# A change to a kernel

A Trainium2 kernel in raw Bass. Each change is traced through the code before it is run; then its result is given, and at the end why.

## The inputs

From the reference program:

~~~python
D_MODEL = 1024
BATCH = 1
SEQ = 256
DEPTH = 1
RET_HEADS = 8
RET_HEAD_DIM = 64
RET_WIDTH = RET_HEADS * RET_HEAD_DIM
RET_CHUNK = 128
MLA_HEADS = 8
MLA_NOPE_DIM = 64
MLA_ROPE_DIM = 32
MLA_V_DIM = 64
MLA_Q_RANK = 256
MLA_KV_RANK = 128
MLA_WIDTH = MLA_HEADS * MLA_V_DIM
MIX_WIDTH = RET_WIDTH + MLA_WIDTH
IN_WIDTH = 4 * RET_WIDTH + MLA_Q_RANK + MLA_KV_RANK + MLA_ROPE_DIM
D_FF = 2816
CONV_WIDTH = 3
Q_BLOCK = 128
ROPE_BASE = 10000.0
EPS = 1e-6
ATTN_GROUPS = ((128, 1), (512, 4), (2048, 16))
ATTN_HEADS_PER_GROUP = 8
ATTN_HEAD_DIM = 64
ATTN_BLOCK = 128
N_ATTN_HEADS = len(ATTN_GROUPS) * ATTN_HEADS_PER_GROUP
ATTN_QKV_WIDTH = 3 * N_ATTN_HEADS * ATTN_HEAD_DIM
ATTN_OUT = ATTN_HEADS_PER_GROUP * ATTN_HEAD_DIM
GLA_HEADS = 4
GLA_DK = D_MODEL // 2
GLA_DV = D_MODEL
GLA_HK = GLA_DK // GLA_HEADS
GLA_HV = GLA_DV // GLA_HEADS
GLA_GATE_RANK = 16
GLA_TAU = 16.0
GLA_CHUNK = 64
D_FF_2 = 4 * D_MODEL
N_BRANCHES = 2
D_IN = sum(_IN_SIZES)
def setup_inputs(seed=0):
    out = dict(first_inputs(seed))
    for name, value in second_inputs(seed + 1).items():
        if name != "x":
            out[name + "_2"] = value
    return out
def setup_inputs(seed=0):
    import zlib
    import numpy as np
    out = dict(_drawn_inputs(seed))
    spreads = {}
    factors = {'ret_gn_w': 5.306,
     'mla_q_norm_w': 8.0,
     'mla_kv_norm_w': 8.0,
     'ffn_norm_w': 3.346,
     'conv_b': 6.606,
     'norm1_g_2': 3.893,
     'attn_q_norm_g_2': 8.0,
     'attn_k_norm_g_2': 8.0,
     'gla_gate_bias_2': 4.11,
     'gla_out_norm_g_2': 8.0,
     'branch_gate_bias_2': 4.026,
     'norm2_g_2': 3.252}
    for name, (base, spread) in spreads.items():
        noise = np.random.default_rng([zlib.crc32(name.encode()), seed]).standard_normal(out[name].shape)
        drawn = base * np.exp(spread * noise) if base else spread * noise
        out[name] = __import__('jax').numpy.asarray(drawn.astype(out[name].dtype))
    for name, factor in factors.items():
        out[name] = (out[name] * factor).astype(out[name].dtype)
    return out
~~~

## The kernel

This version passes the check below. Parts that the changes do not touch are left out, as marked.

~~~python
from collections import namedtuple
from contextlib import ExitStack
import numpy as np
import concourse.bass as bass
from concourse import mybir
P = 128
F32 = mybir.dt.float32
F32R = mybir.dt.float32r
I32 = mybir.dt.int32
ALU = mybir.AluOpType
ACT = mybir.ActivationFunctionType
AX = mybir.AxisListType
TOKENS, D = 256, 1024
TT = TOKENS // P
# ... lines 15 to 18 left out
RH, RD = 8, 64
RW = RH * RD
MH, NOPE, PE_D, MV = 8, 64, 32, 64
# ... lines 22 to 54 left out
C_DIL = C_DECAY + RH * 3 * P
C_LEVEL = C_DIL + 8 * P
C_END = C_LEVEL + (LEVELS + 1) * P
def constants():
# ... lines 59 to 66 left out
    for h in range(RH):
        log_gamma = np.log1p(-(2.0 ** (-5.0 - h)))
        for n, shift in enumerate((0, P, 0)):
            d = shift + i[None, :] - i[:, None]
            at = C_DECAY + (3 * h + n) * P
            t[:, at:at + P] = np.where(d >= 0, np.exp(log_gamma * np.maximum(d, 0)), 0) * RD ** -0.5
    for a in range(TT):
        for block, (g, b) in enumerate(((0, 0), (0, 1), (1, a), (2, a))):
            d = 2 * i[:, None] + a - (2 * i[None, :] + b)
            ok = (d >= 0) & (d % DIL[g] == 0) & (d <= P * DIL[g])
            at = C_DIL + (4 * a + block) * P
# ... lines 78 to 138 left out
SEMAPHORES = (
    "x_in first_x0 first_x1 first_x2 first_x3 first_w0 first_w1 first_w2 first_w3 first_w4 first_w5 first_w6 first_x_hi first_w_hi first_w_lo slab2_half act_warm pe_warm ident_in pos_in consts_in vecs_in fw_in gate_up_in levels_in dil_in out_stored "
    "hi_done lo_done mm_done acc_free0 acc_free1 "
    "act_chain dve_chain pool_chain "
# ... lines 143 to 149 stand in the diff
    "gla_turned gla_qT gla_kT pa_done row_done row_taken gla_logits gla_z  gla_soft gla_diff "
    "gla_e gla_qe gla_level gla_taken gla_o gla_go gla_ssq gla_ready gate_free gate_done "
    "go_turned go_hi go_lo "
# ... lines 153 to 158 left out
def two_blocks_kernel(nc, w, consts, out):
    with ExitStack() as ctx:
        def sb(name, shape, dt=F32):
            return ctx.enter_context(nc.sbuf_tensor(name, shape, dt))
        bank = ctx.enter_context(nc.psum_tensor("bank", [P, 8, 512], F32))
# ... lines 164 to 169 left out
        ident = sb("ident", [P, P])
# ... lines 171 to 173 left out
        st = sb("stats", [P, 96])
# ... lines 175 to 177 left out
        acc_free = (s.acc_free0, s.acc_free1)
# ... lines 179 to 188 left out
        a_hi, a_lo = a_both[:, 0], a_both[:, 1]
        h2_both = a_both[:, :, 4:12]
        h2_hi, h2_lo = h2_both[:, 0], h2_both[:, 1]
        def area(at, *dims):
            n = 1
            for d in dims:
                n *= d
            v = arena[:, at:at + n]
            if len(dims) == 2:
                return v.rearrange("p (a b) -> p a b", b=dims[1])
            if len(dims) == 3:
                return v.rearrange("p (a b c) -> p a b c", b=dims[1], c=dims[2])
            if len(dims) == 4:
                return v.rearrange("p (a b c d) -> p a b c d", b=dims[1], c=dims[2], d=dims[3])
            return v
# ... lines 204 to 206 left out
        def flat(v):
            return v.rearrange("p a b -> p (a b)")
# ... lines 209 to 213 left out
        def pair(c, width=512):
            return bank[:, 2 * (c % 2):2 * (c % 2) + 2, 0:width]
        xn = area(0, TT, D)
        proj = area(4096, TT, 2464)
        causal = area(9024, 3 * P)
        decay = area(9408, RH, 3 * P)
        q_pe = area(12480, TT, MH, PE_D)
        ret_w = area(12992, RH, 3 * P)
        ret_out = area(12992, TT, RW)
        sT = area(16064, 2, 2, 3 * P)
        mqT = area(17600, MH // 2, TOKENS)
        mkT = area(18624, MH // 2, TOKENS)
        qpT = area(19648, 2, TOKENS)
        kpT = area(20160, 2, TOKENS)
        v_tok = area(20672, TT, MH * MV)
# ... lines 229 to 236 stand in the diff
        xT = area(17600 + KT, KT, TOKENS)
        r_row = area(2048, TOKENS)
        warm = area(4096, TOKENS)
# ... lines 240 to 286 left out
        def gate_slab(f):
            slot = (2 * M_PA + f) % RING
            narrow = raw[:, M_PA % RAW, f * 64:(f + 1) * 64].rearrange("p (k o c) -> p k o c", o=1, c=16)
            return (lambda t_: t_[:, slot, 0:512].rearrange("p (k r c) -> p k r c", r=8, c=16),
# ... lines 291 to 296 stand in the diff
        @block.sync
        def _(sp):
            def load_slab(slot, m, dst, src):
# ... lines 300 to 323 left out
            sp.dma_start(ident[:], consts[:, C_IDENT:C_IDENT + P]).then_inc(s.ident_in, 16)
# ... lines 325 to 328 left out
            sp.dma_start(decay, consts[:, C_DECAY:C_DIL].rearrange("p (h c) -> p h c", h=RH)).then_inc(s.consts_in, 16)
            sp.dma_start(gain_row, w.ffn_norm_row.rearrange("(o d) -> o d", o=1).to_broadcast([P, D])).then_inc(s.gain_in, 16)
# ... lines 331 to 350 left out
            sp.dma_start(fw, w.final_norm_w.rearrange("(o d) -> o d", o=1).to_broadcast([P, D])).then_inc(s.fw_in, 16)
# ... lines 352 to 375 left out
        @block.gpsimd
        def _(gp):
            steps = 0
            def link(ins):
                nonlocal steps
                steps += 1
                ins.then_inc(s.pool_chain, 1)
                gp.wait_ge(s.pool_chain, steps)
# ... lines 384 to 394 left out
        @block.tensor
        def _(pe):
# ... lines 397 to 428 left out
            def chunk_rows(n, c, width, lhs, ready=None, halves=(0, 1, 2, 3), kn=2, free=None):
                if halves == LAST:
                    last_halves(n + 2, width, (4, 6), kn, lhs, [[(pair(c, width)[:, a], 0, width)] for a in range(TT)],
                                ready)
                    return
                for e in halves:
                    if e == 0:
                        pe.wait_ge(acc_free[c % 2], c // 2 if free is None else free)
                    half_rows(n + e, width, kn * e, kn, lhs, [[(pair(c, width)[:, a], 0, width)] for a in range(TT)],
# ... lines 438 to 477 left out
            def turn_x(src, added, banks=(4, 5, 6, 7)):
                for a in range(TT):
                    added(a)
                    for k in range(KT):
                        ins = turn(bank[:, banks[k // 2], k % 2 * TOKENS + a * P:k % 2 * TOKENS + (a + 1) * P],
# ... lines 483 to 485 left out
            def turn_tiles(count, src, done, banks=(4, 5, 6, 7), free=None):
                for k in range(count):
                    b = banks[k // 2]
                    if k % 2 == 0 and free:
                        free(k // 2)
                    for a in range(TT):
                        at = k % 2 * TOKENS + a * P
                        ins = turn(bank[:, b, at:at + P], src(a, k))
                    if k % 2 == 1 or k == count - 1:
                        ins.then_inc(done, 1)
            h, al = (h_hi, h_lo), (a_hi, a_lo)
# ... lines 497 to 501 left out
            for k in range(KT):
# ... lines 503 to 508 left out
                for a in range(TT):
                    ins = passes(pair(0, 416)[:, a], h_hi[:, k, a * P:(a + 1) * P], h_lo[:, k, a * P:(a + 1) * P],
# ... lines 511 to 517 left out
            turn_tiles(3, lambda a, k: proj[:, a, 2048 + k * P:2176 + k * P], s.latents_turned)
# ... lines 519 to 521 left out
            for a in range(TT):
                for k in range(2):
                    q = (10 + k) % RING
                    ins = passes(bank[:, 6, a * 256:(a + 1) * 256], a_hi[:, k, a * P:(a + 1) * P],
                                 a_lo[:, k, a * P:(a + 1) * P], w_hi[:, q, 512:768], w_lo[:, q, 512:768], k == 0, k == 1)
            ins.then_inc(s.uq_pe_done, 1)
            pe.wait_ge(s.acc_free1, 1)
            for j in range(MH // 2):
                for k in range(2):
                    q = (10 + k) % RING
                    ins = passes(bank[:, 2 + j // 2, j % 2 * TOKENS:(j % 2 + 1) * TOKENS], w_hi[:, q, j * P:(j + 1) * P],
                                 w_lo[:, q, j * P:(j + 1) * P], a_hi[:, k, :], a_lo[:, k, :], k == 0, k == 1)
            ins.then_inc(s.mm_done, 2)
            pe.wait_ge(s.lo_done, 13)
            for j in range(MH // 2):
                q = 12 % RING
                ins = passes(bank[:, 4 + j // 2, j % 2 * TOKENS:(j % 2 + 1) * TOKENS], w_hi[:, q, j * P:(j + 1) * P],
                             w_lo[:, q, j * P:(j + 1) * P], a_hi[:, 2, :], a_lo[:, 2, :], True, True)
            ins.then_inc(s.mm_done, 1)
            pe.wait_ge(s.acc_free1, 2)
# ... lines 542 to 545 left out
            for g in range(2):
                for a in range(TT):
                    turn(bank[:, 2, g * TOKENS + a * P:g * TOKENS + (a + 1) * P],
                         q_pe[:, a, 4 * g:4 * g + 4, :].rearrange("p h c -> p (h c)"))
            for o in range(2):
                for a in range(TT):
                    ins = turn(bank[:, 3, o * TOKENS + a * P:o * TOKENS + (a + 1) * P],
                               k_pe[:, a, o * PE_D:o * PE_D + P])
            ins.then_inc(s.mla_pe_turned, 1)
            def unit(n, u, k, c, lhs, first, last):
# ... lines 556 to 558 left out
                for a in range(TT):
                    ins = passes(out_bank(c, a) if c >= C_OUT else pair(c)[:, a], lhs[0][:, k, a * P:(a + 1) * P], lhs[1][:, k, a * P:(a + 1) * P],
# ... lines 561 to 564 left out
            def fill_units(count):
                for _ in range(count):
                    i = filled[0]
                    filled[0] += 1
                    if i == 0:
                        pe.wait_ge(s.mla_peT, 1)
                    if i == 8:
                        pe.wait_ge(s.acc_free0, 4)
                    unit(16 + i // 2, i % 2, i % 8, 7 + i // 8, h, i % 8 == 0, i % 8 == 7)
            def mla_score(j):
                if j == 0:
                    pe.wait_ge(s.mla_peT, 1)
                    pe.wait_ge(s.acc_free1, 3)
                else:
                    pe.wait_ge(s.mla_masked, 2 * j)
                for part in range(4):
                    for e in range(2):
                        b, rows = bank[:, 4 + e, :], slice(e * NOPE, (e + 1) * NOPE)
                        if part % 2 == 0:
                            q_, k_ = mqT[rows, j, :], mkT[rows, j, :]
                        else:
                            q_, k_ = qpT[rows, j // 2, :], kpT[rows, j % 2, :]
                        if part < 2:
                            ins = nc.tensor.matmul(b[:, 0:P], q_[:, 0:P], k_[:, 0:P], start=part == 0, stop=part == 1)
# ... lines 589 to 618 stand in the diff
                    pe.wait_ge(s.ret_kT, 1)
                else:
                    pe.wait_ge(s.ret_masked, 2 * j)
                for part in range(2):
                    for e in range(2):
                        r = e * RD
                        q_, k_ = rqT[r:r + RD, j, :], rkT[r:r + RD, j, :]
                        if part == 0:
                            nc.tensor.matmul(bank[:, 2 + e, 0:2 * P], k_[:, 0:P], q_, start=True, stop=True)
                        else:
                            ins = nc.tensor.matmul(bank[:, 2 + e, 2 * P:3 * P], k_[:, P:2 * P], q_[:, P:2 * P], start=True,
                                                   stop=True)
                ins.then_inc(s.ret_scores, 1)
# ... lines 632 to 662 stand in the diff
                pe.wait_ge(s.ret_masked, hd + 1)
                v = [proj[:, a, 1024 + hd * RD:1024 + (hd + 1) * RD] for a in range(TT)]
                o = [bank[:, 4 + hd // 4, a * 256 + hd % 4 * RD:a * 256 + (hd % 4 + 1) * RD] for a in range(TT)]
# ... lines 666 to 671 left out
                ins.then_inc(s.ret_o_head, 1)
            pe.wait_ge(s.acc_free0, 5)
            for i in range(8):
# ... lines 675 to 681 stand in the diff
                            ins = turn(bank[:, (6, 7, 4, 5)[k], a * P:(a + 1) * P], ret_out[:, a, k * P:(k + 1) * P])
                            if a == 1:
                                ins.then_inc(s.mixed_turned, 1)
# ... lines 685 to 688 left out
            def turn_half(a, half):
                pe.wait_ge(s.x_scaled, 2 * half + a + 1)
                for k in range(4 * half, 4 * half + 4):
                    ins = turn(bank[:, 4 + 2 * a + half, k % 4 * P:(k % 4 + 1) * P], xn[:, a, k * P:(k + 1) * P])
                ins.then_inc(s.x_turned, 1)
            pe.wait_ge(s.lo_done, 32)
            for a in range(TT):
                for k in range(4):
# ... lines 697 to 700 left out
                    ins = passes(out_bank(C_OUT + 1, a), a_hi[:, k, a * P:(a + 1) * P], a_lo[:, k, a * P:(a + 1) * P],
# ... lines 702 to 729 left out
            pe.wait_ge(s.acc_free1, 5)
# ... lines 731 to 735 left out
            for a in range(TT):
                ins = nc.tensor.matmul(bank[:, 3, a * P:(a + 1) * P], st[:, 2 + a:3 + a].to_broadcast([P, P]), ident[:],
# ... lines 738 to 759 left out
            def down_tile(a, n, at, final, parts=((0, (0, 1)), (1, (0, 1)))):
                for k, columns in parts:
# ... lines 762 to 764 left out
                    for acc, c0, c1 in [down_banks[a][b] for b in columns]:
                        ins = passes(acc, a_hi[:, at + k, a * P:(a + 1) * P], a_lo[:, at + k, a * P:(a + 1) * P],
# ... lines 767 to 772 left out
            def turn_tile(a):
                pe.wait_ge(s.x_tiles, 2 + a)
                for half in range(2):
                    for k in range(4):
                        ins = turn(bank[:, 4 * a + half, k * P:(k + 1) * P], x[:, a, (4 * half + k) * P:(4 * half + k + 1) * P])
# ... lines 778 to 787 left out
            pe.wait_ge(s.acc_free1, 5)
            for a in range(TT):
                for e in range(4):
# ... lines 791 to 797 left out
                    for k in range(2):
                        t = 2 * e + k
                        ins = passes(pair(C_GLA)[:, a], h_hi[:, t, a * P:(a + 1) * P], h_lo[:, t, a * P:(a + 1) * P],
# ... lines 801 to 804 left out
            pe.wait_ge(s.acc_free1, 6)
# ... lines 806 to 813 left out
            for a in range(TT):
                ins = nc.tensor.matmul(bank[:, 3, a * P:(a + 1) * P],
                                       st[:, 8 + a:9 + a].to_broadcast([P, P]), ident[:], start=True, stop=True)
            ins.then_inc(s.pa_done, 1)
            chunk_rows(n2 + 10, C_GLA + 3, 512, h, halves=(0, 1))
            pe.wait_ge(s.acc_free1, 7)
# ... lines 820 to 825 left out
            turn_tiles(4, lambda a, k: gqk[:, 0, a, k * P:(k + 1) * P], s.gla_turned, (4, 5))
# ... lines 827 to 829 left out
            turn_tiles(4, lambda a, k: gqk[:, 1, a, k * P:(k + 1) * P], s.gla_turned, (6, 7))
            chunk_rows(n2 + 14, C_GLA + 4, 512, h)
            pe.wait_ge(s.gla_qT, 1)
            for a in range(TT):
                ins = nc.tensor.matmul(bank[:, 4, a * P:(a + 1) * P],
                                       st[:, 8 + a:9 + a].to_broadcast([P, P]), ident[:], start=True, stop=True)
# ... lines 836 to 894 left out
            def fill(parts):
                for _ in range(parts):
# ... lines 897 to 899 left out
                    if part == 0:
                        pe.wait_ge(s.lo_done, n + 1)
                        if f == 0:
                            pe.wait_ge(s.acc_free1, 13)
# ... lines 904 to 987 left out
            pe.wait_ge(s.acc_free1, 15)
            turn_tiles(4, lambda a, k: x[:, a, k * P:(k + 1) * P], s.x_turned, (4, 5))
            pe.wait_ge(s.lo_done, 2 * M_OUT2 + 8)
            for a in range(TT):
                for k in range(4):
# ... lines 993 to 995 left out
                    ins = passes(pair(C_OUT2 + 1)[:, a], h_hi[:, 4 + k, a * P:(a + 1) * P], h_lo[:, 4 + k, a * P:(a + 1) * P],
# ... lines 997 to 1033 left out
        @block.scalar
        def _(act):
            chain = [0]
            def link(ins):
                chain[0] += 1
                ins.then_inc(s.act_chain, 1)
                act.wait_ge(s.act_chain, chain[0])
            def split_hi(n, size, cols, i=None):
# ... lines 1042 to 1052 left out
                nc.scalar.copy(dst, raw_half(m % RAW, half, size, cols)).then_inc(s.hi_done, 1)
            def hi(*ns, i=None):
                for n in ns:
                    _, size, cols = table[n // 2] if n // 2 in table else (None, HALF, ffn_columns(n // 2))
                    split_hi(n, size, cols, i)
            def evacuate(dst, src, c, mm, func=ACT.Copy, rms=None):
                act.wait_ge(s.mm_done, mm)
                if rms is None:
                    ins = nc.scalar.activation(dst, src, func)
                else:
                    for a in range(TT):
                        ins = nc.scalar.activation(dst[:, a], src[:, a], func, scale=st[:, rms + a:rms + a + 1])
                ins.then_inc(acc_free[c % 2], 1)
# ... lines 1066 to 1084 left out
            nc.scalar.copy(st[:, 95:96], st[:, 94:95])
            for k in range(KT):
# ... lines 1087 to 1092 left out
                nc.scalar.copy(w_hi[:, k // 2, k % 2 * 416:k % 2 * 416 + 416], first_slab(k)).then_inc(
# ... lines 1094 to 1096 left out
            for c, width, at in ((0, QR, 4), (QR, KVR, 6)):
                for a in range(TT):
                    ins = nc.scalar.activation(proj[:, a, 1024 + c:1024 + c + width], pair(0)[:, a, c:c + width], ACT.Square, scale=width ** -0.5,
# ... lines 1100 to 1106 left out
            for c, width, at in ((0, QR, 5), (QR, KVR, 7), (QR + KVR, PE_D, 3)):
                ins = nc.scalar.activation(proj[:, 1, 2048 + c:2048 + c + width], pair(0)[:, 1, c:c + width], ACT.Copy,
# ... lines 1109 to 1113 left out
            turned_hi(a_hi, 0, 3, s.latents_turned, 0,
                      lambda k: column("mla_q_norm_w", k) if k < 2 else column("mla_kv_norm_w"), s.latents_hi)
            evacuate(proj[:, :, 0:512], pair(1), 1, 8, rms=2)
            hi(12, 13)
            act.wait_ge(s.uq_pe_done, 1)
            nc.scalar.copy(q_pe.rearrange("p a h c -> p (a h c)"), bank[:, 6, :]).then_inc(s.acc_free1, 1)
# ... lines 1120 to 1122 left out
            nc.scalar.activation(flat(mqT), flat(bank[:, 2:4, :]), ACT.Copy, scale=-QK ** -0.5).then_inc(s.acc_free0, 1)
            hi(15)
            evacuate(flat(mkT), flat(bank[:, 4:6, :]), 5, 13)
            evacuate(v_tok, bank[:, 6:8, :], 6, 14)
            hi(16)
            act.wait_ge(s.mla_pe_turned, 1)
            nc.scalar.activation(flat(qpT), bank[:, 2, :], ACT.Copy, scale=-QK ** -0.5)
            nc.scalar.copy(flat(kpT), bank[:, 3, :]).then_inc(s.mla_peT, 1)
            hi(17, 18)
            def weights(j):
                for e in range(2):
                    hd = 2 * j + e
                    act.wait_ge(s.mla_masked, hd + 1)
                    for a in range(TT):
                        row = sT[:, j % 2, e, 0:P] if a == 0 else sT[:, j % 2, e, P:3 * P]
                        at = 2 * hd + a
# ... lines 1139 to 1189 stand in the diff
            act.wait_ge(s.ret_centred, 1)
            nc.scalar.activation(xn[:, :, 0:512], proj[:, :, 0:512], ACT.Square, scale=RD ** -0.5).then_inc(s.ret_sq, 1)
            hi(28, 29, 30)
            turned_hi(a_hi, 0, 4, s.mixed_turned, 0, lambda k: column("ret_gn_w", k), s.mixed_hi, (6, 7, 4, 5), True)
# ... lines 1194 to 1198 left out
            def ffn_hi(a, half):
                act.wait_ge(s.x_turned, 2 * half + a + 1)
                nc.scalar.copy(h_hi[:, 4 * half:4 * half + 4, a * P:(a + 1) * P],
# ... lines 1202 to 1212 left out
            act.wait_ge(s.acc_free1, 5)
# ... lines 1214 to 1217 left out
            nc.scalar.copy(rms_row, bank[:, 3, 0:TOKENS]).then_inc(s.ffn_row_in, 1)
            def scaled_hi(half):
                act.wait_ge(s.ffn_scaled, half + 1)
                nc.scalar.copy(h2_hi[:, 4 * half:4 * half + 4, :].rearrange("p k (a t) -> p a k t", a=TT),
# ... lines 1222 to 1233 left out
            def up_copy(e, v, mm):
                act.wait_ge(s.mm_done, mm)
                nc.scalar.copy(up1[:, v, e, :].rearrange("p (f t) -> p f t", f=2),
                               bank[:, 2 * v:2 * v + 2, TOKENS:2 * TOKENS]).then_inc(s.ffn_low, 1)
            def ff1_chunk(j, e, mm, split1, split2, split3):
# ... lines 1239 to 1251 left out
                nc.scalar.copy(flat(a_hi[:, 2 * e:2 * e + 2, :]), act1[:, e, :]).then_inc(s.act_hi_done, 1)
# ... lines 1253 to 1272 left out
            def act_hi(chunk, e, at):
                act.wait_ge(s.act_ready, chunk + 1)
                nc.scalar.copy(flat(a_hi[:, at:at + 2, :]), act1[:, e, :]).then_inc(s.act_hi_done, 1)
# ... lines 1276 to 1313 left out
            evacuate(gqk[:, 0], pair(C_GLA), C_GLA, n2 + 4, rms=8)
            act.wait_ge(raw_in[M_PA % RAW], 16 * (M_PA // RAW + (M_PA % RAW > 0)))
            for f in range(2):
                act.wait_ge(s.mm_done, n2 + 8 + f - RING + 1)
                wide, narrow = gate_slab(f)
                nc.scalar.copy(wide(w_hi), narrow).then_inc(s.hi_done, 1)
            hi(n2 + 10, n2 + 11)
            evacuate(gqk[:, 1], pair(C_GLA + 1), C_GLA + 1, n2 + 8, rms=8)
            def spread(o, half):
                k = slice(4 * half, 4 * half + 4)
                nc.scalar.copy(h2_both[:, o, k, :].rearrange("p k (o t) -> p k o t", o=TT),
# ... lines 1325 to 1385 left out
            for a in range(TT):
                act.wait_ge(s.gla_o, a + 1)
                nc.scalar.copy(go[:, a, :], flat(bank[:, 4 + 2 * a:6 + 2 * a, :])).then_inc(s.gla_go, 1)
# ... lines 1389 to 1404 left out
            def weights_back(u):
# ... lines 1406 to 1408 left out
                nc.scalar.copy(ppT[:, u % 2, :], bank[:, 6, :]).then_inc(s.att_pt, 1)
# ... lines 1410 to 1434 left out
            def mixed_hi(q):
                act.wait_ge(s.mix_ready, q + 1)
                nc.scalar.copy(flat(h_hi[:, 2 * q:2 * q + 2, :]), mix[:, 0, q % 2, :]).then_inc(s.mix_hi, 1)
# ... lines 1438 to 1468 left out
            def ff2_chunk(j, e, mm, split1, split2):
                act.wait_ge(s.mm_done, mm)
                nc.scalar.copy(up2[:, e, :].rearrange("p (f t) -> p f t", f=2),
# ... lines 1472 to 1474 left out
                nc.scalar.copy(flat(h_hi[:, 2 * e:2 * e + 2, :]), square2[:, e, :]).then_inc(s.up_hi, 1)
# ... lines 1476 to 1488 left out
        @block.vector
        def _(dve):
            chain = [0]
            def link(ins):
                chain[0] += 1
                ins.then_inc(s.dve_chain, 1)
                dve.wait_ge(s.dve_chain, chain[0])
            def lo(*ns, i=None):
                for n in ns:
                    _, size, cols = table[n // 2] if n // 2 in table else (None, HALF, ffn_columns(n // 2))
                    dve.wait_ge(s.hi_done, n + 1 if i is None else i * 12 + n + 1)
                    dst, h = w_lo[:, n % RING, 0:size], w_hi[:, n % RING, 0:size].bitcast(F32)
                    if cols:
                        dst = dst.rearrange("p (k c) -> p k c", c=cols // 2)
                        h = h.rearrange("p (k c) -> p k c", c=cols // 2)
                    nc.vector.tensor_tensor(dst, raw_half(n // 2 % RAW, n % 2, size, cols), h, ALU.subtract).then_inc(
                        s.lo_done, 1)
# ... lines 1506 to 1533 left out
            def rotate(t, heads, width, lane, a):
                half = width // 2
                x1, x2 = t[:, a, :, 0:half], t[:, a, :, half:width]
                cos, sin = [angle[:, f, a, lane:lane + half].rearrange("p (o f) -> p o f", o=1).to_broadcast(
                    [P, heads, half]) for f in range(2)]
                t1, t2 = [rope_tmp[:, f, 0:heads * half].rearrange("p (h f) -> p h f", f=half) for f in range(2)]
                nc.vector.tensor_tensor(t1, x1, sin, ALU.mult)
                nc.vector.tensor_tensor(t2, x2, sin, ALU.mult)
                nc.vector.tensor_tensor(x1, x1, cos, ALU.mult)
                link(nc.vector.tensor_tensor(x2, x2, cos, ALU.mult))
                nc.vector.tensor_tensor(x1, x1, t2, ALU.subtract)
                return nc.vector.tensor_tensor(x2, x2, t1, ALU.add)
# ... lines 1546 to 1593 left out
            for c, width, at in ((0, QR, 4), (QR, KVR, 6), (QR + KVR, PE_D, 2)):
                ins = nc.vector.tensor_scalar(proj[:, 0, 2048 + c:2048 + c + width], pair(0)[:, 0, c:c + width], st[:, at:at + 1],
# ... lines 1596 to 1599 left out
            turned_lo(a_lo, a_hi, 0, 3, s.latents_hi, 0,
# ... lines 1601 to 1603 left out
            key_pe = proj[:, :, 2432:2464].rearrange("p a (h c) -> p a h c", h=1)
            link(rotate(key_pe, 1, PE_D, 32, 0))
            link(rotate(key_pe, 1, PE_D, 32, 1))
            k_slots = k_pe.rearrange("p a (o c) -> p a o c", c=PE_D)
            nc.vector.memset(k_slots[:, :, 1::2, :], 0.0)
            nc.vector.tensor_copy(k_slots[:, :, 0::2, :], key_pe.to_broadcast([P, TT, 3, PE_D]))
            lo(12, 13)
            ret_q, ret_k = [proj[:, :, c:c + 512].rearrange("p a (h c) -> p a h c", c=RD) for c in (0, 512)]
            dve.wait_ge(s.acc_free1, 2)
            link(rotate(q_pe, MH, PE_D, 32, 0))
            rotate(q_pe, MH, PE_D, 32, 1).then_inc(s.mla_q_ready, 1)
            lo(14, 15)
            dve.wait_ge(s.mla_q_ready, 1)
            link(rotate(ret_q, RH, RD, 0, 0))
            lo(16)
            rotate(ret_q, RH, RD, 0, 1).then_inc(s.ret_roped, 1)
            lo(17)
            def masked_scores(j):
                dve.wait_ge(s.mla_scores, j + 1)
# ... lines 1623 to 1647 stand in the diff
                    if hd % 2 == 0:
                        dve.wait_ge(s.ret_scores, hd // 2 + 1)
                    nc.vector.tensor_tensor(ret_w[:, hd, :], bank[:, 2 + hd % 2, 0:3 * P], decay[:, hd, :],
# ... lines 1651 to 1686 stand in the diff
            summed = [bank[:, 4 + r, :].rearrange("p (a h c) -> p a h c", a=2, c=RD) for r in range(2)]
            for r in range(2):
                if r == 1:
# ... lines 1690 to 1693 left out
            link(nc.vector.tensor_scalar(st[:, 48:64], st[:, 48:64], -1.0 / RD, None, ALU.mult))
            for r in range(2):
                ins = nc.vector.tensor_tensor(oh[:, :, 4 * r:4 * r + 4, :], summed[r],
                                              mean[:, :, 4 * r:4 * r + 4].to_broadcast([P, TT, 4, RD]), ALU.add)
# ... lines 1698 to 1700 left out
            nc.vector.tensor_tensor(ret_out, proj[:, :, 0:512], proj[:, :, 1536:2048], ALU.mult)
            dve.wait_ge(s.ret_sq, 1)
            link(nc.vector.tensor_reduce(st[:, 64:80].rearrange("p (a h) -> p a h", a=2),
                                         xn[:, :, 0:512].rearrange("p a (h c) -> p a h c", c=RD), AX.X, ALU.add))
            inverse_root(st[:, 64:80])
            for a in range(TT):
                y = ret_out[:, a, :].rearrange("p (h c) -> p h c", c=RD)
                nc.vector.tensor_tensor(y, y, var[:, a].to_broadcast([P, RH, RD]), ALU.mult).then_inc(s.ret_y, 1)
            lo(28)
            turned_lo(a_lo, a_hi, 0, 4, s.mixed_hi, 0, lambda k: column("ret_gn_w", k), s.mixed_lo, (6, 7, 4, 5), True)
            lo(29, 30, 31)
            def add_chunk(c, first, mm):
                dve.wait_ge(s.mm_done, mm)
                xc = x[:, :, 512 * (c - first):512 * (c - first) + 512]
                nc.vector.tensor_tensor(xc, pair(c), xc, ALU.add).then_inc(acc_free[c % 2], 1)
            def add_tile(c, first, a, count, done):
                dve.wait_ge((s.tile_done, s.mm_done)[a], count)
                xc = x[:, a, 512 * (c - first):512 * (c - first) + 512]
                nc.vector.tensor_tensor(xc, out_bank(c, a) if first == C_OUT else pair(c)[:, a], xc, ALU.add).then_inc(done, 1)
# ... lines 1720 to 1740 left out
            add_tile(C_OUT + 1, C_OUT, 1, 32, s.acc_free1)
            dve.wait_ge(s.acc_free1, 5)
# ... lines 1743 to 1751 left out
            def rescale(half):
                nc.vector.tensor_tensor(scaled[:, half].rearrange("p a (k t) -> p a k t", t=P),
                                        bank[:, 4 + half:8:2].rearrange("p a (k t) -> p a k t", t=P),
                                        rows.to_broadcast([P, TT, 4, P]), ALU.mult).then_inc(s.ffn_scaled, 1)
# ... lines 1756 to 1761 left out
            def tap(j, row):
                return vec[:, 2 * j + row:2 * j + row + 1] if isinstance(j, int) else vec[:, bass.ds(j * 2 + row, 1)]
            def up_sum(j, e, v):
                if isinstance(j, int) and j < 2:
                    dve.wait_ge(s.mm_done, 2 * M_FF1 + 4 * j + 2 * v + 2)
                    nc.vector.tensor_tensor(up1[:, v, e, :].rearrange("p (f a t) -> p f a t", f=2, a=TT),
                                            bank[:, 2 * v:2 * v + 2, 0:TOKENS].rearrange("p f (a t) -> p f a t", a=TT),
                                            rms_row.rearrange("p (o a t) -> p o a t", o=1, a=TT).to_broadcast([P, 2, TT, P]),
# ... lines 1770 to 1787 left out
            def ff1_chunk(j, e, split1, split2, split3):
# ... lines 1789 to 1798 left out
                nc.vector.tensor_tensor(flat(a_lo[:, 2 * e:2 * e + 2, :]), act1[:, e, :],
                                        flat(a_hi[:, 2 * e:2 * e + 2, :]).bitcast(F32), ALU.subtract).then_inc(
# ... lines 1801 to 1821 left out
            def act_lo(chunk, e, at):
                dve.wait_ge(s.act_hi_done, chunk + 1)
                nc.vector.tensor_tensor(flat(a_lo[:, at:at + 2, :]), act1[:, e, :], flat(a_hi[:, at:at + 2, :]).bitcast(F32),
# ... lines 1825 to 1923 left out
            for t in range(3 * AG + 2):
                n = n2 + 18 + 4 * t
                if 1 <= t <= LEVELS + 1:
                    dve.wait_ge(s.gla_e, t)
                    nc.vector.tensor_tensor(flat(qe), flat(gqT), z, ALU.mult)
                    nc.vector.tensor_tensor(flat(ke), flat(gkT), z, ALU.mult).then_inc(s.gla_qe, 1)
# ... lines 1930 to 1951 left out
                if t == 1:
                    nc.vector.tensor_copy(flat(g_cross), bank[:, 4, :]).then_inc(s.gla_taken, 1)
# ... lines 1954 to 2021 left out
            def mixed(q, mm):
# ... lines 2023 to 2032 left out
                nc.vector.tensor_tensor(flat(h_lo[:, 2 * q:2 * q + 2, :]), mix[:, 0, q % 2, :],
                                        flat(h_hi[:, 2 * q:2 * q + 2, :]).bitcast(F32), ALU.subtract).then_inc(s.mix_lo, 1)
# ... lines 2035 to 2064 left out
            def ff2_chunk(j, e, split1, split2):
# ... lines 2066 to 2073 left out
                nc.vector.tensor_tensor(flat(h_lo[:, 2 * e:2 * e + 2, :]), square2[:, e, :],
                                        flat(h_hi[:, 2 * e:2 * e + 2, :]).bitcast(F32), ALU.subtract).then_inc(
# ... lines 2076 to 2121 left out
~~~

## The check

Each version is built for the chip and then run in the instruction-level simulator with its race detector on. The run must end, and the outputs must be finite and agree with the reference within bounds. A version can fail by a data race, a semaphore race, a deadlock, NaN or inf, wrong values, a read of memory that it has not written, or a refusal by the build. The simulator fills memory that was never written with NaN and refuses most reads of bytes that still belong to an earlier tile.

## Change 1, to the kernel above

~~~diff
--- before.py
+++ after.py
@@ -143,7 +143,7 @@
     "ssq inverse_rms gain_in ffn_rms ffn_row ffn_row_in ffn_scaled ffn_hi_done ffn_lo_done x_scaled x_turned h_hi_done h_lo_done h_spread x_added x_tiles tile_done "
     "trig_arg trig latent_scaled latents_turned latents_hi latents_lo "
     "uq_pe_done mla_q_ready mla_pe_turned mla_peT mla_scores mla_masked mla_exp "
-    "mla_turned mla_pt mla_inverse mla_pv mla_rows mla_o mla_hi mla_lo "
+    "mla_normed mla_turned mla_pt mla_pv mla_hi mla_lo "
     "ret_roped ret_q_turned ret_k_turned ret_qT ret_kT ret_scores ret_masked ret_o_head "
     "ret_centred ret_sq ret_y mixed_turned mixed_hi mixed_lo "
     "ffn_low ffn_summed taps tap1 gate_conv val_conv gate_silu act_ready act_hi_done act_lo_done "
@@ -229,8 +229,6 @@
         k_pe = area(25472, TT, 5 * PE_D)
         rqT = area(21696, RH // 2, TOKENS)
         rkT = area(22720, RH // 2, TOKENS)
-        mla_row = area(23744, TOKENS)
-        o_mla = area(24000, 2, TOKENS)
         pT = area(24512, 2, 3 * P)
         rope_tmp = area(0, 2, RH * RD // 2)
         gain0 = area(17600, KT)
@@ -291,6 +289,7 @@
                     narrow.to_broadcast([P, 4, 8, 16]))
         def out_bank(c, a):
             return bank[:, 2 * (c - C_OUT) + a, :]
+        mla_turns, mla_out = flat(bank[:, 6:8, :])[:, 0:6 * P], bank[:, 7, 2 * P:4 * P]
         def turn(dst, src, rows=P):
             return nc.tensor.transpose(dst, src, ident[0:rows, 0:rows])
         block = ctx.enter_context(nc.Block())
@@ -589,30 +588,25 @@
                         else:
                             ins = nc.tensor.matmul(b[:, P:3 * P], q_[:, P:2 * P], k_, start=part == 2, stop=part == 3)
                 ins.then_inc(s.mla_scores, 1)
-            def mla_turn(hd):
-                pe.wait_ge(s.mla_exp, hd + 1)
-                if hd == 0:
+            def mla_turn(j):
+                pe.wait_ge(s.mla_normed, j + 1)
+                if j == 0:
                     pe.wait_ge(s.acc_free0, 3)
                 else:
-                    pe.wait_ge(s.mla_pt, hd)
-                for n in range(3):
-                    ins = turn(bank[:, 6, n * P:(n + 1) * P], sT[:, hd // 2 % 2, hd % 2, n * P:(n + 1) * P])
+                    pe.wait_ge(s.mla_pt, j)
+                for e in range(2):
+                    for n in range(3):
+                        ins = turn(mla_turns[:, (3 * e + n) * P:(3 * e + n + 1) * P], sT[:, j % 2, e, n * P:(n + 1) * P])
                 ins.then_inc(s.mla_turned, 1)
             def mla_value(j):
-                pe.wait_ge(s.mla_pt, 2 * j + 2)
-                pe.wait_ge(s.mla_inverse, j + 1)
+                pe.wait_ge(s.mla_pt, j + 1)
                 if j >= 1:
-                    pe.wait_ge(s.mla_o, j)
+                    pe.wait_ge(s.mla_lo, j)
                 for block, (a, t) in enumerate(((0, 0), (1, 0), (1, 1))):
                     for e in range(2):
                         c = (2 * j + e) * MV
-                        nc.tensor.matmul(bank[e * MV:(e + 1) * MV, 7, a * P:(a + 1) * P], v_tok[:, t, c:c + MV],
-                                         pT[:, e, block * P:(block + 1) * P], start=t == 0, stop=t == a)
-                for a in range(TT):
-                    for e in range(2):
-                        at = 32 + 4 * j + 2 * e + a
-                        ins = nc.tensor.matmul(bank[e * MV:(e + 1) * MV, 7, TOKENS + a * P:TOKENS + (a + 1) * P],
-                                               st[:, at:at + 1].to_broadcast([P, MV]), ident[:], start=True, stop=True)
+                        ins = nc.tensor.matmul(mla_out[e * MV:(e + 1) * MV, a * P:(a + 1) * P], v_tok[:, t, c:c + MV],
+                                               pT[:, e, block * P:(block + 1) * P], start=t == 0, stop=t == a)
                 ins.then_inc(s.mla_pv, 1)
             def ret_score(j):
                 if j == 0:
@@ -632,31 +626,33 @@
             unit(15, 0, 6, 2, h, False, False)
             mla_score(0)
             unit(15, 1, 7, 2, h, False, True)
-            for j in range(MH // 2):
-                fill_units(2 if j == 0 else 1)
-                mla_turn(2 * j)
-                if j == 2:
-                    pe.wait_ge(s.acc_free1, 4)
-                    pe.wait_ge(s.ret_roped, 1)
-                    turn_tiles(4, lambda a, k: proj[:, a, k * P:(k + 1) * P], s.ret_q_turned, (2, 3))
-                if j == 3:
-                    ret_score(0)
-                fill_units(1)
-                mla_turn(2 * j + 1)
-                if j + 1 < MH // 2:
-                    mla_score(j + 1)
-                if j == 2:
-                    pe.wait_ge(s.ret_qT, 1)
-                    pe.wait_ge(s.ret_roped, 2)
-                    turn_tiles(4, lambda a, k: proj[:, a, 512 + k * P:640 + k * P], s.ret_k_turned, (2, 3))
-                if j == 3:
-                    ret_score(1)
-                fill_units(1)
-                if j == 3:
-                    ret_score(2)
-                mla_value(j)
-                if j + 1 < MH // 2:
-                    fill_units(1)
+            fill_units(3)
+            mla_score(1)
+            mla_turn(0)
+            fill_units(4)
+            mla_value(0)
+            mla_score(2)
+            mla_turn(1)
+            fill_units(4)
+            mla_value(1)
+            mla_score(3)
+            mla_turn(2)
+            pe.wait_ge(s.acc_free1, 4)
+            pe.wait_ge(s.ret_roped, 1)
+            turn_tiles(4, lambda a, k: proj[:, a, k * P:(k + 1) * P], s.ret_q_turned, (2, 3))
+            fill_units(1)
+            pe.wait_ge(s.ret_qT, 1)
+            pe.wait_ge(s.ret_roped, 2)
+            turn_tiles(4, lambda a, k: proj[:, a, 512 + k * P:640 + k * P], s.ret_k_turned, (2, 3))
+            fill_units(2)
+            mla_value(2)
+            ret_score(0)
+            mla_turn(3)
+            fill_units(1)
+            ret_score(1)
+            fill_units(1)
+            ret_score(2)
+            mla_value(3)
             ret_score(3)
             pe.wait_ge(s.mla_masked, MH)
             for hd in range(RH):
@@ -675,7 +671,6 @@
                 if i < 4:
                     pe.wait_ge(s.mla_lo, i + 1)
                 if i == 7:
-                    pe.wait_ge(s.mla_o, MH // 2)
                     for a in range(TT):
                         pe.wait_ge(s.ret_y, a + 1)
                         for k in range(4):
@@ -1139,51 +1134,36 @@
                         ins = nc.scalar.activation(row, row, ACT.Exp, scale=-1.0, bias=st[:, 16 + at:17 + at],
                                                    accum_out=st[:, 32 + at:33 + at])
                     ins.then_inc(s.mla_exp, 1)
-            def mla_weights_back(hd):
-                act.wait_ge(s.mla_turned, hd + 1)
-                if hd >= 2:
-                    act.wait_ge(s.mla_pv, hd // 2)
-                nc.scalar.copy(pT[:, hd % 2, :], bank[:, 6, 0:3 * P]).then_inc(s.mla_pt, 1)
-            def inverse_rows(j):
+            def mla_weights_back(j):
+                act.wait_ge(s.mla_turned, j + 1)
+                if j >= 1:
+                    act.wait_ge(s.mla_pv, j)
+                nc.scalar.copy(flat(pT), mla_turns).then_inc(s.mla_pt, 1)
+            def out_hi_mla(j):
                 act.wait_ge(s.mla_pv, j + 1)
-                if j >= 1:
-                    act.wait_ge(s.mla_o, j)
-                nc.scalar.copy(mla_row, bank[:, 7, TOKENS:2 * TOKENS]).then_inc(s.mla_rows, 1)
-            def out_hi_mla(j):
-                act.wait_ge(s.mla_o, j + 1)
-                nc.scalar.copy(a_hi[:, 4 + j, :], o_mla[:, j % 2, :]).then_inc(s.mla_hi, 1)
+                nc.scalar.copy(a_hi[:, 4 + j, :], mla_out).then_inc(s.mla_hi, 1)
             weights(0)
             evacuate(proj[:, :, 512:1024], pair(2), 2, 16, rms=2)
+            hi(19, 20)
             mla_weights_back(0)
-            hi(19, 20)
+            weights(1)
+            hi(21, 22)
+            out_hi_mla(0)
             mla_weights_back(1)
-            weights(1)
-            inverse_rows(0)
-            hi(21)
-            out_hi_mla(0)
-            mla_weights_back(2)
-            hi(22)
-            mla_weights_back(3)
+            hi(23)
             weights(2)
             evacuate(proj[:, :, 1024:1536], pair(7), 7, 20, rms=2)
-            inverse_rows(1)
-            hi(23)
+            hi(24)
             out_hi_mla(1)
-            mla_weights_back(4)
+            mla_weights_back(2)
             act.wait_ge(s.ret_q_turned, 2)
             nc.scalar.copy(flat(rqT), flat(bank[:, 2:4, :])).then_inc(s.ret_qT, 1)
-            hi(24)
-            mla_weights_back(5)
             weights(3)
             act.wait_ge(s.ret_k_turned, 2)
             nc.scalar.copy(flat(rkT), flat(bank[:, 2:4, :])).then_inc(s.ret_kT, 1)
-            inverse_rows(2)
-            hi(25)
+            hi(25, 26)
             out_hi_mla(2)
-            mla_weights_back(6)
-            hi(26)
-            mla_weights_back(7)
-            inverse_rows(3)
+            mla_weights_back(3)
             evacuate(proj[:, :, 1536:2048], pair(8), 8, 24, ACT.Silu, rms=2)
             out_hi_mla(3)
             hi(27)
@@ -1623,25 +1603,25 @@
                 if j == 0:
                     dve.wait_ge(s.consts_in, 32)
                 if j >= 2:
-                    dve.wait_ge(s.mla_turned, 2 * j - 2)
+                    dve.wait_ge(s.mla_turned, j - 1)
                 for e in range(2):
                     for a in range(TT):
                         at, cols = 16 + 4 * j + 2 * e + a, slice(0, P) if a == 0 else slice(P, 3 * P)
                         ins = nc.vector.tensor_tensor_reduce(sT[:, j % 2, e, cols], bank[:, 4 + e, cols], causal[:, cols],
                                                              1.0, FAR, ALU.add, ALU.min, st[:, at:at + 1])
                     ins.then_inc(s.mla_masked, 1)
-            def inverse_sums(j):
+            def mla_norm(j):
                 dve.wait_ge(s.mla_exp, 2 * j + 2)
                 at = 32 + 4 * j
-                nc.vector.reciprocal(st[:, at:at + 4], st[:, at:at + 4]).then_inc(s.mla_inverse, 1)
-            def over_sums(j):
-                dve.wait_ge(s.mla_rows, j + 1)
-                if j >= 2:
-                    dve.wait_ge(s.mla_lo, j - 1)
-                nc.vector.tensor_tensor(o_mla[:, j % 2, :], bank[:, 7, 0:TOKENS], mla_row, ALU.mult).then_inc(s.mla_o, 1)
+                link(nc.vector.reciprocal(st[:, at:at + 4], st[:, at:at + 4]))
+                for e in range(2):
+                    for a in range(TT):
+                        row = sT[:, j % 2, e, 0:P] if a == 0 else sT[:, j % 2, e, P:3 * P]
+                        ins = nc.vector.tensor_scalar(row, row, st[:, at + 2 * e + a:at + 2 * e + a + 1], None, ALU.mult)
+                ins.then_inc(s.mla_normed, 1)
             def out_lo_mla(j):
                 dve.wait_ge(s.mla_hi, j + 1)
-                nc.vector.tensor_tensor(a_lo[:, 4 + j, :], o_mla[:, j % 2, :], a_hi[:, 4 + j, :].bitcast(F32),
+                nc.vector.tensor_tensor(a_lo[:, 4 + j, :], mla_out, a_hi[:, 4 + j, :].bitcast(F32),
                                         ALU.subtract).then_inc(s.mla_lo, 1)
             def ret_masks(*heads):
                 for hd in heads:
@@ -1651,36 +1631,31 @@
                                             ALU.mult).then_inc(s.ret_masked, 1)
             masked_scores(0)
             lo(18)
-            inverse_sums(0)
+            mla_norm(0)
+            lo(19)
+            masked_scores(1)
             dve.wait_ge(s.acc_free0, 4)
             dve.wait_ge(s.ret_roped, 1)
             link(rotate(ret_k, RH, RD, 0, 0))
-            lo(19)
-            masked_scores(1)
+            mla_norm(1)
             lo(20)
-            inverse_sums(1)
-            over_sums(0)
+            rotate(ret_k, RH, RD, 0, 1).then_inc(s.ret_roped, 1)
             lo(21)
             out_lo_mla(0)
-            rotate(ret_k, RH, RD, 0, 1).then_inc(s.ret_roped, 1)
             masked_scores(2)
-            lo(22)
-            inverse_sums(2)
-            over_sums(1)
-            lo(23)
+            lo(22, 23)
+            mla_norm(2)
+            lo(24)
             out_lo_mla(1)
             masked_scores(3)
-            lo(24)
-            inverse_sums(3)
-            over_sums(2)
+            mla_norm(3)
             lo(25)
             out_lo_mla(2)
             ret_masks(0, 1)
             lo(26)
             ret_masks(2, 3, 4, 5)
-            over_sums(3)
+            out_lo_mla(3)
             ret_masks(6, 7)
-            out_lo_mla(3)
             oh = proj[:, :, 0:512].rearrange("p a (h c) -> p a h c", c=RD)
             mean = st[:, 48:64].rearrange("p (a h o) -> p a h o", a=2, o=1)
             var = st[:, 64:80].rearrange("p (a h o) -> p a h o", a=2, o=1)
~~~

### Trace

1. The hunks in order.
- Semaphores: `mla_normed` is added; `mla_inverse`, `mla_rows`, `mla_o` go.
- Arena: `mla_row` and `o_mla` are removed.
- New views: `mla_turns` is flat columns 0:768 of banks 6:8, so all of bank 6 and bank 7 columns 0:256. `mla_out` is bank 7 columns 256:512.
- PE: `mla_turn(j)` turns six blocks after `mla_normed`; `mla_value(j)` writes `mla_out`, waits `mla_pt >= j+1` and `mla_lo >= j`; the broadcast matmuls go.
- PE schedule unrolled.
- PE out-projection: the wait `mla_o >= 4` at `i == 7` is removed.
- ACT: `mla_weights_back(j)` copies `mla_turns` to `flat(pT)`; `out_hi_mla` reads `mla_out`; schedule reordered.
- DVE: `masked_scores` waits `mla_turned >= j-1`; `mla_norm` scales `sT` in place; `out_lo_mla` reads `mla_out`; schedule reordered.

2. Shapes and operands. `pT = area(24512, 2, 3 * P)` is 768 columns, matching `mla_turns`. Block `3e+n` lands at `pT[:, e, n*P]`, as `mla_value` reads it. Each turn is 128 columns at a multiple of 128, so none crosses a bank: blocks 0..3 go to bank 6, blocks 4 and 5 to bank 7 columns 0:256. `out_lo_mla` has one PSUM input. `fill_units` totals 3+4+4+1+2+1+1 = 16; the old loop gave 5+4+4+3 = 16. The counts agree.

3. Arithmetic. The exp sum for head `2j+e`, tile `a` sits at `32 + 2*hd + a = 32 + 4j + 2e + a`, and `mla_norm` reads `at + 2 * e + a` with `at = 32 + 4 * j`. Rows of `sT` are queries on partitions, so a per-partition scalar is the right normaliser. `link` puts a semaphore between the reciprocal and its use as a scalar. In `mla_value` the last t=1 matmuls accumulate in partitions 0:64 and 64:128 separately; the `start` of e=1 touches other quadrants than e=0. Values hold.

4. Bank 7 is now shared by the turns and `mla_out`. The Trainium skill, page "PSUM — Partial Sum Buffer", states that two engines on one bank and quadrant collide even at disjoint columns, and must be guarded by bank. In the old code the turns wrote bank 6 only. Accesses to bank 7 per trip j are now: T(j) PE turn, B(j) ACT copy back, V(j) PE value, H(j) ACT hi read, L(j) DVE lo read.

5. Ordered pairs. B(j) waits `mla_turned >= j+1` and `mla_pv >= j`. V(j) waits `mla_pt >= j+1` and `mla_lo >= j`. H(j) waits `mla_pv >= j+1`. L(j) waits `mla_hi >= j+1`. T(j) waits `mla_pt >= j`. These close T→B→V→H→L and L(j-1)→V(j).

6. Is T(1) ordered against H(0)? PE order: `mla_value(0)`, `mla_score(2)`, `mla_turn(1)`. T(1) waits:
- `mla_normed >= 2`. DVE `mla_norm(1)` waits `mla_exp >= 4`, from ACT `weights(1)`, which stands before `hi(21, 22)` and `out_hi_mla(0)`.
- `mla_pt >= 1`, from B(0), also before H(0).
- `mla_score(2)` waits `mla_masked >= 4`, from `masked_scores(1)`, earlier still.
- The fills before V(0) are i=3..6, units 17 to 19; none can depend on H(0), which needs V(0).
On the other side H(0) waits only `mla_pv >= 1`, and `hi(21, 22)` before it waits inside left-out lines; those likely need `mm_done` of earlier units. No wait on `mla_hi` or `mla_lo` appears in `mla_turn`. So T(1) writing bank 7 columns 0:256 on all 128 partitions and H(0) reading bank 7 columns 256:512 both follow V(0) with nothing between them. This is an unordered PE write and ACT read of one bank.

7. T(1) against L(0). DVE order: `mla_norm(1)`, `lo(20)`, rotate, `lo(21)`, `out_lo_mla(0)`. T(1) is released by `mla_norm(1)`, which precedes L(0); L(0) waits `mla_hi >= 1` only. PE write and DVE read of bank 7 are unordered. B(1) against L(0): ACT runs `out_hi_mla(0)` then `mla_weights_back(1)`, waiting `mla_turned >= 2` and `mla_pv >= 1`; neither involves L(0). Both read bank 7, and the same page counts an ACT read against a DVE read as a collision.

8. Middle and last trips. T(2) waits `mla_normed >= 3`; DVE runs `mla_norm(2)`, `lo(24)`, `out_lo_mla(1)`, so T(2) again overlaps H(1) and L(1). T(3) follows `mla_value(2)` and `ret_score(0)`, waits `mla_normed >= 4`; `mla_norm(3)` precedes `out_lo_mla(2)`. `ret_kT` comes from ACT before `out_hi_mla(2)`. The same gap repeats on every trip after the first.

9. First trip. T(0) waits `acc_free0 >= 3`, the wait that covered the `v_tok` evacuation of banks 6:8 (count 1 latents, 2 `mqT`, 3 `v_tok`, as far as printed). That evacuation reads both banks, so bank 7 is free. Closed.

10. `sT` reuse. `masked_scores(2)` overwrites slot 0 and waits `mla_turned >= 1`, T(0) done; `masked_scores(3)` waits 2, T(1) done. `mla_norm(j)` follows exp by `mla_exp >= 2j+2`, and T(j) follows it by `mla_normed`. `pT`: B(j) waits V(j-1). All covered.

11. Removed wait `mla_o >= 4`. The turns at `i == 7` write banks 6, 7, 4, 5. `mla_lo >= i+1` for i up to 3 reaches 4, which covers L(3), and through it H(3), V(3), B(3). The removal is harmless.

12. Deadlock, trip by trip. PE `mla_score(1)` needs `masked_scores(0)`. T(0) needs `mla_norm(0)`, after `lo(18)`, whose `hi(17, 18)` precedes `weights(0)`. DVE `acc_free0 >= 4` comes from the evacuation after `weights(0)`, needing unit 15. Fills i=3..6 need `lo(19)`, after `hi(19, 20)`, which precedes B(0); T(0) is issued after only units up to i=2. Fills i=7..10 reach unit 21; `lo(21)` needs `hi(21, 22)`, before H(0). V(1) needs L(0), which needs H(0). Fills i=11..13 reach unit 22, i=14,15 unit 23; `lo(22, 23)` follows `masked_scores(2)` and `hi(23)`. `hi(24)` precedes H(1); its internal waits and the ring depth are left out. V(3) needs L(2) and B(3); `ret_score(1)` needs `ret_masks(0, 1)` after L(2). No printed cycle appears.

13. Weighing. Shapes, values, counts and first reads hold, and no deadlock shows in the printed lines. The fault met first is step 6: `mla_turn(1)` writes bank 7 while `out_hi_mla(0)` reads `mla_out` in the same bank with no semaphore between them, followed by the DVE read in step 7 and repeats on trips 2 and 3. The missing order exists on every schedule. The bytes are disjoint, so the forecast rests on the bank rule. The expected result is a PSUM bank conflict reported as a data race.

Verdict before the run: it fails with a data race (chance of passing: 10 in 100).

### Result

The version failed with a data race.

~~~text
PsumBankConflict: PSUM bank conflict (core 0): PE WRITE(bank) and the earlier Activation READ(bank) both use PSUM bank 7, partitions 0-31, and nothing orders them: the earlier instruction is Activation instruction #73 and engine PE is only synchronized with Activation instructions through #70.
Prior Instruction I-4901 : ACT TensorCopy wait:S[mla_pv]>=1 out=[dt.float32r@a_both_set+1024:[[6144, 128], [1, 256]]] in=[dt.float32@bank_set+3840:[[4096, 128], [1, 256]]]  update:S[mla_hi]++1
Current Instruction I-929 :  PE Matmult out=[dt.float32@bank_set+3584:[[4096, 128], [1, 128]]] in=[dt.float32@ident_set:[[128, 128], [1, 128]], dt.float32@arena_set+17344:[[26016, 128], [1, 128]]] start_tensor_calc=True stop_tensor_calc=True is_transpose=True tile_size=(128, 128) tile_position=(0, 0) 
~~~

## Trying a fix

Step 6 found this fault. The earlier instruction, Activation #73 (I-4901), is `out_hi_mla(0)`, reading bank 7 column 256 after `mla_pv >= 1`; PE I-929 is block 4 of `mla_turn(1)`, at bank 7 column 0, ordered only through Activation #70. `mla_turn(j)` must wait for both readers.

~~~diff
--- before.py
+++ after.py
@@ -594,5 +594,5 @@
                     pe.wait_ge(s.acc_free0, 3)
                 else:
-                    pe.wait_ge(s.mla_pt, j)
+                    pe.wait_ge(s.mla_lo, j)
                 for e in range(2):
                     for n in range(3):
~~~

`mla_lo >= j` follows both `mla_out` reads of pair `j - 1`, and through `mla_hi`, `mla_pv` and `mla_pt` also the copy back that the old wait covered. Copy back `j` then follows too. The risk is deadlock, since turn `j` now precedes fills that once ran beside these reads. The printed order needs only earlier PE work there; the left-out ring waits of `hi(22)`, `hi(24)` and `hi(26)` likely hold. Chance of passing: 86 in 100.

The patched version passed the check.

The run confirms that turns ordered after `out_lo_mla` of the previous pair pass the check, with no deadlock; the patched version was not run on a chip. The patch cures the fault. It gives up the overlap of turn `j`, and of the fills behind it, with the reads of pair `j - 1`. The forecast's ring waits were a guess at left-out lines. The later `mla_lo` wait in `mla_value` is now redundant; moving it up, in place of adding a second one, would also do.

## Why change 1 failed

The rule that decides the case is stated by the Trainium skill, page "PSUM — Partial Sum Buffer": two engines that use one bank and quadrant need an order even at disjoint columns. Before the change the turns wrote bank 6 only, and `mla_value`, the writer of bank 7, waited `mla_o >= j`. By that page an overlap on a chip raises a collision error and corrupts reads (not run).

The trace in hindsight. Step 6 decided it, naming the pair, bank 7 and the missing wait.

The result settles step 13's doubt: unordered accesses by two engines to one bank and quadrant are refused even at disjoint columns. It also shows that the left-out waits in `hi(21, 22)` give no order for this pair.

The pairs of steps 7 and 8 (turn or copy back against `out_lo_mla` on trips 1 to 3, and turn against `out_hi_mla` on trips 2 and 3) were not reported, since the check stopped first. The patched version lacks them: each turn after the first waits `mla_lo >= j`, and the copy back follows the turn.

Steps 6, 9 and 12 rested partly on left-out lines. Step 12's deadlock check was made for the failing order, which was not run past this point; the passing run covers the patched order only.

To carry over. When a change widens a PSUM view so that it spills into a bank holding another result, list every engine's access to that bank per trip. Check that any two accesses by different engines to the same bank and quadrant are ordered, directly or through a chain of waits, even at disjoint columns and even when both are reads.
